# A change to a kernel

A Trainium2 kernel in Tile for eight cores. Each change is traced through the code before it is run; then its result is given, and at the end why.

## The inputs

From the reference program:

~~~python
D_MODEL = 1024
BATCH = 1
SEQ = 256
DEPTH = 2
N_MEM = 256
BLOCK_Q = 128
EPS = 1e-6
ROPE_THETA = 10000.0
DA_HEADS = 4
DA_DIM = 64
DA_QK = DA_HEADS * 2 * DA_DIM
DA_V = DA_HEADS * 2 * DA_DIM
SB_HEADS = 4
SB_DIM = 128
SB_W = SB_HEADS * SB_DIM
GD_HEADS = 4
GD_DIM = 128
GD_W = GD_HEADS * GD_DIM
GD_CONV = 4
GD_CHUNK = 64
N_BRANCH = 3
IN_SPLITS = (DA_QK, DA_QK, DA_V, SB_W, SB_W, SB_W, GD_W, GD_W, GD_W, GD_W, GD_HEADS, GD_HEADS, N_BRANCH * D_MODEL)
D_IN = 2 * DA_QK + DA_V + 3 * SB_W + 4 * GD_W + 2 * GD_HEADS + N_BRANCH * D_MODEL
X_HEADS = 4
X_DIM = 128
X_W = X_HEADS * X_DIM
D_FF_DENSE = 2816
N_EXPERTS = 8
TOP_K = 2
D_FF_EXPERT = 3584
N_DENSE_LAYERS = (DEPTH + 1) // 2
N_MOE_LAYERS = DEPTH // 2
kernel_name = 'hybrid_diff_stickbreak_deltanet_moe'
~~~

The reference program's inputs, by name, type and shape, before any split over the cores:

~~~text
x: bfloat16 [1, 256, 1024]
mem: bfloat16 [1, 256, 1024]
norm_mix: bfloat16 [2, 1024]
w_in: bfloat16 [2, 1024, 8200]
gd_conv: bfloat16 [2, 4, 1536]
lam_q1: bfloat16 [2, 64]
lam_k1: bfloat16 [2, 64]
lam_q2: bfloat16 [2, 64]
lam_k2: bfloat16 [2, 64]
da_subln: bfloat16 [2, 128]
gd_a_log: bfloat16 [2, 4]
gd_dt_bias: bfloat16 [2, 4]
gd_norm: bfloat16 [2, 128]
w_br_a: bfloat16 [2, 512, 1024]
w_br_b: bfloat16 [2, 512, 1024]
w_br_c: bfloat16 [2, 512, 1024]
w_out: bfloat16 [2, 1024, 1024]
norm_x: bfloat16 [2, 1024]
norm_mem: bfloat16 [2, 1024]
w_q_x: bfloat16 [2, 1024, 512]
w_kv_x: bfloat16 [2, 1024, 1024]
w_o_x: bfloat16 [2, 512, 1024]
norm_ffn: bfloat16 [2, 1024]
w_gate_dense: bfloat16 [1, 1024, 2816]
w_up_dense: bfloat16 [1, 1024, 2816]
w_down_dense: bfloat16 [1, 2816, 1024]
w_router: bfloat16 [1, 1024, 8]
w_gate_exp: bfloat16 [1, 8, 1024, 3584]
w_up_exp: bfloat16 [1, 8, 1024, 3584]
w_down_exp: bfloat16 [1, 8, 3584, 1024]
norm_final: bfloat16 [1024]
~~~

## The kernel

This version passes the check below. Parts that the changes do not touch are left out, as marked.

~~~python
import math
import numpy as np
import ml_dtypes
import concourse.bass as bass
import concourse.tile as tile
from concourse import mybir
BF = mybir.dt.bfloat16
F16 = mybir.dt.float16
F32 = mybir.dt.float32
I32 = mybir.dt.int32
A = mybir.AluOpType
AF = mybir.ActivationFunctionType
AX = mybir.AxisListType
ALL = ("core_a", "core_b", "hbm")
GRP = [list(range(8))]
EPS = 1e-6
NEG = -1.0e30
RS128 = 128.0 ** -0.5
def input_shard_spec():
    return {
        "w_br_a": (None, None, ALL),
        "w_br_b": (None, None, ALL),
# ... lines 23 to 36 left out
def _tables():
# ... lines 38 to 46 left out
        same = (i[:, None] // (2 * s)) == (i[None, :] // (2 * s))
# ... lines 48 to 63 left out
    C = np.zeros((128, 256), np.float32)
    S = np.zeros((128, 256), np.float32)
    for p in range(128):
        C[p] = c[:, p % 32]
        S[p] = -s[:, p % 32] if (p % 64) < 32 else s[:, p % 32]
    t["rope"] = np.concatenate([C, S], axis=1)
    t["ropeh"] = np.stack([np.concatenate([C[:, h * 128:h * 128 + 128], S[:, h * 128:h * 128 + 128]], 1) for h in range(2)]).reshape(256, 256)
    t["iota"] = np.tile(np.arange(256, dtype=np.float32)[None], (128, 1))
    t["eye8"] = np.eye(8, dtype=np.float32)
    return t
def kernel(tc, ins, outs):
    nc = tc.nc
    out = outs[0]
    pid = nc.partition_id()
# ... lines 78 to 82 left out
    def table(name, dt):
        key = (name, dt)
        if key not in tb:
            arr = tabs[name]
            if dt == BF:
                arr = arr.astype(ml_dtypes.bfloat16)
            elif dt == F16:
                arr = arr.astype(np.float16)
            tb[key] = nc.inline_tensor(np.ascontiguousarray(arr), name=f"tab_{name}_{dt.name if hasattr(dt, 'name') else dt}".replace(".", "_"))
        return tb[key]
    from contextlib import ExitStack
    es = ExitStack()
    with es:
        reg = es.enter_context(tc.sbuf_pool(name="reg", bufs=1))
        pp = es.enter_context(tc.psum_pool(name="ps", bufs=4))
        flip = [0]
        def PS(shape, dt=F32, tag=None):
            if tag is None:
                flip[0] ^= 1
                tag = "go"[flip[0]]
            return pp.tile(shape, dt, tag="ps" + tag, name="ps" + tag)
        def PG(shape, dt=F32):
            return PS(shape, dt, "g")
        def PO(shape, dt=F32):
            return PS(shape, dt, "o")
        KB = 1024
        SLOT = 24 * KB
        BYTES = {BF: 2, F16: 2, F32: 4, I32: 4}
        def R(shape, dt, name, off):
            return reg.tile(shape, dt, name=name, offset=off)
        class Area:
            def __init__(self, base, limit):
                self.base, self.cur, self.limit, self.memo = base, base, limit, {}
            def __call__(self, shape, dt, name, tag=None):
                tag = tag or name
                n = BYTES[dt]
# ... lines 119 to 128 left out
        LOW = 7 * SLOT
        TOP = LOW + 39 * KB + 768
        CT = Area(LOW, LOW + 11 * KB)
        MA = Area(LOW + 11 * KB, TOP)
        MIX = Area(5 * SLOT, 7 * SLOT)
        FFA = Area(5 * SLOT, 7 * SLOT)
        agC = MA([128, 8, 296], BF, "agC0", "agC")
        MB = Area(LOW + 11 * KB + 4736, TOP)
        AG = {"agA", "agB", "agC", "agD"}
        class _W:
            cur = MIX
        area = _W()
        def W(shape, dt, name, tag=None):
            if tag in AG and area.cur is not MB or tag == "agC":
                return MA(shape, dt, name, tag)
            return area.cur(shape, dt, name, tag)
        mm = nc.tensor.matmul
        act = nc.scalar.activation
        V = nc.vector
        G = nc.gpsimd
        nc.scalar.preload_act_table_set("natural_log_exp_and_others")
        def after(ins, prev):
            tc.add_manual_dep(ins.ins, prev.ins.name, mybir.DependencyInfo(mybir.DependencyClass.Sync, mybir.DependencyReason.DATA), reason="pace")
        pace = []
        def bulk(out, in_, depth=3):
            d = nc.sync.dma_start(out=out, in_=in_)
            if len(pace) >= depth:
                after(d, pace[-depth])
            pace.append(d)
        identb = CT([128, 128], BF, "identb")
        identh = CT([128, 128], F16, "identh")
        identf = CT([128, 128], F32, "identf")
        U = CT([128, 128], F32, "U")
# ... lines 162 to 167 left out
        onesb = CT([128, 128], BF, "onesb")
        onesf = CT([128, 256], F32, "onesf")
        onehot = CT([128, 8], F32, "onehot")
        epsc = CT([128, 1], F32, "epsc")
        onec = CT([128, 1], F32, "onec")
        cb = MA([128, 4, 128], BF, "cb")
# ... lines 174 to 177 left out
        gtc = CT([128, 24], F32, "gtc")
# ... lines 179 to 184 left out
        nexpA = MA([128, 2], F32, "nexpA")
        sgn = MA([128, 2, 2], F32, "sgn")
        dtv = MA([128, 2, 2, 2], F32, "dtv")
        gfin = CT([128, 1024], BF, "gfin")
        wr = CT([128, 8], BF, "wr")
        wrf = CT([128, 8], F32, "wrf")
        MA.memo["diag"] = (MA.cur, 3 * KB)
        XA = Area(MA.cur, MA.cur + 3 * KB)
        MA.cur += 3 * KB
        xin = R([128, 2, 1024], BF, "xin", 3 * SLOT)
        memin = R([128, 2, 1024], BF, "memin", 3 * SLOT + 4 * KB)
        memg = [R([128, 8, 256], F16, "memg%d" % l, 3 * SLOT + 8 * KB + l * 4 * KB) for l in range(2)]
        xg0 = R([128, 8, 256], F16, "xg0", 3 * SLOT + 16 * KB)
        xown = R([128, 2, 128], BF, "xown", 3 * SLOT + 20 * KB)
        S = nc.sync
        S.dma_start(out=rows[0:8, :], in_=ins["norm_mix"][0].rearrange("(a p) -> a p", p=128))
        for b in range(2):
            S.dma_start(out=xin[:, b, :], in_=ins["x"][0, b * 128:(b + 1) * 128, :])
        S.dma_start(out=cb[:], in_=table("cb", BF)[:, :].rearrange("p (a q) -> p a q", a=4))
        for s3 in (1, 0, 2):
            S.dma_start(out=rowc[s3 * 4:s3 * 4 + 4, :], in_=ins["gd_conv"][0, :, bass.ds(s3 * 512 + g * 128, 128)])
# ... lines 206 to 208 left out
        G.dma_start(out=rowb[0:16, :], in_=ins["norm_mem"][:, :].rearrange("l (a p) -> (l a) p", p=128))
        G.dma_start(out=rowb[16:18, :], in_=ins["da_subln"][:, :])
        G.dma_start(out=rowb[18:20, :], in_=ins["gd_norm"][:, :])
        G.dma_start(out=rowb[20:21, :], in_=ins["norm_mix"][1:2, bass.ds(pid * 128, 128)])
        G.dma_start(out=rowb[21:23, :], in_=ins["norm_x"][:, :])
        G.dma_start(out=rowb[23:25, :], in_=ins["norm_ffn"][:, :])
        V.tensor_copy(identb[:], cb[:, 0, :])
        mtri = cb[:, 2, :]
        V.tensor_copy(identh[:], cb[:, 0, :])
        V.tensor_copy(identf[:], cb[:, 0, :])
        V.tensor_copy(U[:], cb[:, 1, :])
        V.tensor_copy(lneg[:], cb[:, 3, :])
        win = ins["w_in"]
        lw = {}
        def load_layer_win(l, base):
            d = {}
            DM = (lambda out, in_: bulk(out, in_, 2)) if l else (lambda out, in_: nc.sync.dma_start(out=out, in_=in_))
            wgd = R([128, 4, 8, 128], BF, f"wgd{l}", base)
            wab = R([128, 8, 8], BF, f"wab{l}", base + 8 * KB)
            wv = R([128, 8, 2, 128], BF, f"wv{l}", base + 8 * KB + 128)
            wsb = R([128, 2, 8, 128], BF, f"wsb{l}", base + 12 * KB + 128)
            wda = R([128, 2, 8, 128], BF, f"wda{l}", base + 16 * KB + 128)
            wga = R([128, 3, 8, 128], BF, f"wga{l}", base + 20 * KB + 128)
            wdsw = R([128, 2, 8, 128], BF, f"wdsw{l}", base + 26 * KB + 128)
            def ld(dst, off):
                DM(out=dst, in_=win[l, :, bass.ds(off, 128)].rearrange("(k p) n -> p k n", p=128))
            for i, o in enumerate((3584, 3072)):
                ld(wgd[:, i], o + g * 128)
            if l == 0:
                nc.sync.dma_start(out=lvl[:], in_=table("lvl", F16)[:, :, :])
            DM(out=wab[:], in_=win[l, :, 5120:5128].rearrange("(k p) n -> p k n", p=128))
            ld(wgd[:, 2], 4096 + g * 128)
            ld(wsb[:, 0], 1536 + g * 128)
            ld(wsb[:, 1], 2048 + g * 128)
            if l == 0:
                nc.sync.dma_start(out=msb[:], in_=table("msb", BF)[hs, :].rearrange("p (b q) -> p b q", b=2))
            ld(wv[:, :, 0, :], 2560 + g * 128)
            ld(wv[:, :, 1, :], 1024 + g * 128)
            if l == 0:
                nc.sync.dma_start(out=rope[:], in_=table("rope", F32)[:, :])
                nc.sync.dma_start(out=mda[:], in_=table("mda", BF)[hs, :])
                for i, nme in enumerate(("lam_q1", "lam_k1", "lam_q2", "lam_k2")):
                    nc.sync.dma_start(out=lamv[:, i], in_=ins[nme][:, :].rearrange("l d -> (l d)").unsqueeze(0).to_broadcast([128, 128]).rearrange("p (l d) -> p l d", l=2))
            ld(wda[:, 0], 0 + g * 128)
            ld(wda[:, 1], 512 + g * 128)
            ld(wgd[:, 3], 4608 + g * 128)
            d.update(wgd=wgd, wab=wab, wv=wv, wsb=wsb, wda=wda, wga=wga, wdsw=wdsw, ldg=lambda: [ld(wga[:, i], 5128 + i * 1024 + pid * 128) for i in range(3)])
            return d
        def load_layer_small(l, base):
            d = {}
            DM = (lambda out, in_: bulk(out, in_, 2)) if l else (lambda out, in_: nc.sync.dma_start(out=out, in_=in_))
# ... lines 260 to 270 left out
        def load_wkv(l):
            wkv = R([128, 2, 8, 128], BF, f"wkv{l}", 4 * SLOT + 4 * KB + l * 4 * KB)
            for i in range(2):
                nc.sync.dma_start(out=wkv[:, i], in_=ins["w_kv_x"][l, :, bass.ds(i * 512 + g * 128, 128)].rearrange("(k p) n -> p k n", p=128))
            return wkv
        lw[0] = load_layer_win(0, 0)
        V.memset(onesb[:], 1.0)
        V.memset(onesf[:], 1.0)
        V.memset(epsc[:], EPS)
        V.memset(onec[:], 1.0)
# ... lines 281 to 285 left out
        S.dma_start(out=xown[:], in_=ins["x"][0, :, bass.ds(pid * 128, 128)].rearrange("(b p) d -> p b d", p=128))
        nc.sync.dma_start(out=memin[:], in_=ins["mem"][0].rearrange("(b p) d -> p b d", p=128))
        wkvs = [load_wkv(0), load_wkv(1)]
        FC = [(0, 128), (128, 128), (256, 96)]
# ... lines 290 to 294 left out
        for i, (o, n) in enumerate(FC):
            nc.sync.dma_start(out=wfd[0:n, i, :], in_=ins["w_down_dense"][0, o:o + n, :])
        S.dma_start(out=onehot[:], in_=table("eye8", F32)[bass.ds(pid, 1), :].to_broadcast([128, 8]))
        S.dma_start(out=iota[:], in_=table("iota", F32)[:, :])
        S.dma_start(out=gfin[:], in_=ins["norm_final"][:].unsqueeze(0).to_broadcast([128, 1024]))
        S.dma_start(out=wr[:], in_=ins["w_router"][0])
        for l in (1,):
            for s3 in range(3):
                S.dma_start(out=rowc[l * 12 + s3 * 4:l * 12 + s3 * 4 + 4, :], in_=ins["gd_conv"][l, :, bass.ds(s3 * 512 + g * 128, 128)])
        def moe_load(i):
            sl = [4, 3, 2, 0, 5, 6, 1][i]
            a = R([128, 8, 512], BF, f"mg{i}", sl * SLOT)
            b = R([128, 8, 512], BF, f"mu{i}", sl * SLOT + 8 * KB)
            c = R([128, 4, 1024], BF, f"md{i}", sl * SLOT + 16 * KB)
            for q in range(4):
                bulk(a[:, q * 2:q * 2 + 2], ins["w_gate_exp"][0, 0, q * 256:(q + 1) * 256, i * 512:(i + 1) * 512].rearrange("(k p) n -> p k n", p=128))
            for q in range(4):
                bulk(b[:, q * 2:q * 2 + 2], ins["w_up_exp"][0, 0, q * 256:(q + 1) * 256, i * 512:(i + 1) * 512].rearrange("(k p) n -> p k n", p=128))
            for q in range(4):
                bulk(c[:, q], ins["w_down_exp"][0, 0, i * 512 + q * 128:i * 512 + (q + 1) * 128, :])
            mg_.append(a), mu_.append(b), md_.append(c)
        mg_, mu_, md_ = [], [], []
        psg = PG([128, 8], BF)
        nc.tensor.transpose(psg[:], rows[:], identb[0:8, 0:8])
        V.tensor_copy(gt[:, 0:8], psg[:])
        def gains_conv(l):
            ps = PO([128, 24], BF)
            if l == 0:
                nc.tensor.transpose(ps[:, 0:12], rowc[0:12, :], identb[0:12, 0:12])
            else:
                nc.tensor.transpose(ps[:, 0:24], rowc[0:24, :], identb[0:24, 0:24])
            V.tensor_copy(gtc[:, l * 12:l * 12 + 12], ps[:, l * 12:l * 12 + 12])
        def gains_b():
            ps = PO([128, 25], BF)
            nc.tensor.transpose(ps[:], rowb[:], identb[0:25, 0:25])
            V.tensor_copy(gt[:, 8:33], ps[:])
        def gcol(i):
            return gt[:, i:i + 1]
        def rsqrt_act(dst, src, scale):
            act(dst, src, AF.Ln, bias=epsc[:], scale=scale)
            act(dst, dst, AF.Exp, scale=-0.5)
        def sigmoid_act(dst, yc, n=128):
            act(dst, yc, AF.Exp, scale=-1.0)
            act(dst, dst, AF.Ln, bias=onec[0:n])
            act(dst, dst, AF.Exp, scale=-1.0)
        def bcast_rstd(rtok, dst):
            ps = PS([128, 2, 128])
            for b in range(2):
                dg = W([128, 128], F32, "dg", "dg%d" % b)
                V.tensor_scalar(dg[:], identf[:], rtok[:, b:b + 1], None, op0=A.mult)
                mm(ps[:, b, :], onesf[:, 0:128], dg[:], start=True, stop=True)
            V.tensor_copy(dst[:], ps[:].rearrange("p b q -> p (b q)"))
        cnt = [0]
        def exchange(dst, src, pat, kind):
            with tc.collective(replica_groups=GRP, shared_outs=[dst], sems=1) as cc:
                (rs,) = cc.sems
                inc = cc.remote_dma_broadcast_einops(dst, src, remote_sem=rs, **{kind: pat})
                cc.wait_inc(rs, inc, acquire=[dst])
        def dt_prep():
            act(nexpA[:], alog[:, 0, :], AF.Exp)
            V.tensor_scalar(nexpA[:], nexpA[:], -1.0, None, op0=A.mult)
            for l in range(2):
                V.tensor_copy(dtv[:, l, :, 0], alog[:, 1, l:l + 1].to_broadcast([128, 2]))
        def lam_prep():
            G.tensor_tensor(lamp[:], lamv[:, 0:4:2].rearrange("p a l d -> p l a d"), lamv[:, 1:4:2].rearrange("p a l d -> p l a d"), op=A.mult)
            V.tensor_reduce(lams[:], lamp[:], axis=AX.X, op=A.add)
            act(lams[:], lams[:], AF.Exp)
            V.tensor_tensor(neglam[:], lams[:, :, 1], lams[:, :, 0], op=A.subtract)
            LI = [0.8 - 0.6 * math.exp(-0.3 * l) for l in range(2)]
            for l in range(2):
                V.tensor_scalar(neglam[:, l:l + 1], neglam[:, l:l + 1], -LI[l], None, op0=A.add)
                V.tensor_scalar(subg[:, l:l + 1], gcol(24 + l), 1.0 - LI[l], None, op0=A.mult)
        mssq = W([128, 2], F32, "mssq")
        mjunk = R([128, 1024], BF, "mjunk", 4 * SLOT)
        mrt = MA([128, 2], F32, "mrt")
        mrb = W([128, 256], F32, "mrb")
        kT = MA([128, 2, 256], F16, "kT")
        vM = MA([128, 2, 2, 128], F16, "vM")
        def mem_prep():
            for b in range(2):
                act(mjunk[:], memin[:, b, :], AF.Square, accum_out=mssq[:, b:b + 1])
            rsqrt_act(mrt[:], mssq[:], 1.0 / 1024)
            bcast_rstd(mrt, mrb)
            for k in range(8):
                ps = PO([128, 2, 128], BF)
                for b in range(2):
                    nc.tensor.transpose(ps[:, b, :], memin[:, b, k * 128:(k + 1) * 128], identb[:])
                V.tensor_scalar(memg[0][:, k, :], ps[:].rearrange("p b q -> p (b q)"), gcol(8 + k), None, op0=A.mult)
                act(memg[1][:, k, :], ps[:].rearrange("p b q -> p (b q)"), AF.Copy, scale=gcol(16 + k))
        def mem_kv(l):
            w = wkvs[l]
            ps = PS([128, 256])
            for k in range(8):
                mm(ps[:], w[:, 0, k, :], memg[l][:, k, :], start=(k == 0), stop=(k == 7))
            V.tensor_tensor(kT[:, l, :], ps[:], mrb[:], op=A.mult)
            for b in range(2):
                ps = PS([128, 128])
                for k in range(8):
                    mm(ps[:], memg[l][:, k, b * 128:(b + 1) * 128], w[:, 1, k, :], start=(k == 0), stop=(k == 7))
                act(vM[:, l, b, :], ps[:], AF.Copy, scale=mrt[:, b:b + 1])
        xs = CT([128, 256], F32, "xs")
        rt = CT([128, 2], F32, "rt")
# ... lines 397 to 401 left out
        for k in range(8):
# ... lines 403 to 405 left out
            if k in (2, 5):
                act(xg0[:, k, :], ps[:].rearrange("p b q -> p (b q)"), AF.Copy, scale=gcol(k))
            else:
                V.tensor_scalar(xg0[:, k, :], ps[:].rearrange("p b q -> p (b q)"), gcol(k), None, op0=A.mult)
        rsqrt_act(rt[:], xssq[:], 1.0 / 1024)
        bcast_rstd(rt, rb)
        gains_conv(0)
        def own_x():
            ps = PO([128, 2, 128], BF)
            for b in range(2):
                nc.tensor.transpose(ps[:, b, :], xown[:, b, :], identb[:])
            V.tensor_copy(xs[:], ps[:].rearrange("p b q -> p (b q)"))
# ... lines 418 to 421 left out
        def mixer(l, xall, fill=None, mid=None):
            w = lw[l]
            wgd, wab, wv, wsb, wda, wga, wdsw = (w[n] for n in ("wgd", "wab", "wv", "wsb", "wda", "wga", "wdsw"))
            def xgk(k):
                return xall[:, k, :]
            diag = MA([128, 12, 128], F16, "diag%d" % l, "diag")
            for s3 in (1, 0, 2):
                for j in range(4):
                    (V if j % 2 and l == 0 else G).tensor_scalar(diag[:, s3 * 4 + j, :], identh[:], gtc[:, l * 12 + s3 * 4 + j:l * 12 + s3 * 4 + j + 1], None, op0=A.mult)
            def proj(wt, pool=PO, own=False):
                ps = pool([128, 128 if own else 256])
                for k in range(8):
                    mm(ps[:], wt[:, k, :], xgk(k)[:, hs] if own else xgk(k), start=(k == 0), stop=(k == 7))
                return ps
            yc = [W([128, 256], F32, "yc%d" % i) for i in range(3)]
            sg = [W([128, 256], F32, "sc%d" % i) for i in range(3)]
            def conv(i):
                ps = proj(wgd[:, i], PG)
                V.tensor_tensor(pre[:, i, 4:260], ps[:], rb[:], op=A.mult)
                s3 = (1, 0, 2)[i]
                pc = PG([128, 256])
                for j in range(4):
                    mm(pc[:], diag[:, s3 * 4 + j, :], pre[:, i, 1 + j:257 + j], start=(j == 0), stop=(j == 3))
                V.tensor_scalar(yc[i][:], pc[:], -44.0, None, op0=A.max)
            def l2n(i):
                y = yc[i]
                V.tensor_tensor(y[:], y[:], sg[i][:], op=A.mult)
                sq = W([128, 256], BF, "sq%d" % i)
                V.tensor_tensor(sq[:], y[:], y[:], op=A.mult)
                psn = PG([128, 256])
                mm(psn[:], onesb[:], sq[:], start=True, stop=True)
                rsqrt_act(sg[i][:], psn[:], 1.0)
# ... lines 454 to 491 left out
            E = W([128, 3, 128], F32, "E")
# ... lines 493 to 499 left out
            NT = W([128, 3, 128], F16, "NT")
            V.scalar_tensor_tensor(NT[:], psG[:], -1.0, E[:], op0=A.mult, op1=A.mult)
            NTd = NT[:, 0:3:2, :]
            TT = W([128, 2, 128], F16, "TTa")
# ... lines 504 to 519 left out
            T = W([128, 2, 128], F16, "Ta")
            V.tensor_copy(T[:], pst[:])
            def ev(dst, ps):
                V.tensor_copy(dst[:, 0, :], ps[:, 0, :])
                act(dst[:, 1, :], ps[:, 1, :], AF.Copy)
            for k in range(6):
# ... lines 526 to 528 left out
                X = W([128, 2, 128], F16, "X", "X%d" % (k % 2))
# ... lines 530 to 540 left out
                if k < 5:
                    T = W([128, 2, 128], F16, "T", "T%s" % ("b" if k % 2 == 0 else "a"))
                    ev(T, psT)
                TT = W([128, 2, 128], F16, "TT", "TT%s" % ("b" if k % 2 == 0 else "a"))
# ... lines 545 to 553 left out
            AT = W([128, 3, 128], F16, "AT")
# ... lines 555 to 680 left out
            for i in range(3):
                ps = proj(wga[:, i])
                V.tensor_tensor(ga[:, i, :], ps[:], rb[:], op=A.mult)
                V.tensor_scalar(ga[:, i, :], ga[:, i, :], -44.0, None, op0=A.max)
                sigmoid_act(ga[:, i, :], ga[:, i, :])
            og = W([128, 8, 2, 128], F16, "og", "agA")
            exchange(og[:].rearrange("p r a t -> p r (a t)"), omine[:, 0:2, :].rearrange("p a t -> p (a t)"), "R p f -> S p R f", "repeat")
            ogc = W([128, 8, 128], F16, "ogc", "agD")
            exchange(ogc[:], omine[:, 2, :], "R p f -> S p R f", "repeat")
            if fill:
                fill()
            wbr = w["wbr"]
            macc = W([128, 3, 256], F32, "macc", "NTm")
            for i in range(3):
# ... lines 695 to 700 left out
            mm_ = W([128, 256], F16, "mm_")
            V.tensor_tensor(mm_[:], macc[:, 0, :], macc[:, 2, :], op=A.add)
            mg = W([128, 8, 256], F16, "mg", "agB")
            exchange(mg[:], mm_[:], "R p f -> S p R f", "repeat")
            psx = PS([128, 256])
            for k in range(8):
                mm(psx[:], w["wo"][:, k, :], mg[:, k, :], start=(k == 0), stop=(k == 7))
            V.tensor_tensor(xs[:], xs[:], psx[:], op=A.add)
        sqx = CT([128, 256], BF, "sqx")
        def send_x(gi, dt, tag):
            snd = CT([128, 132], F32, "snd" + tag, "snd")
            act(snd[:, 0:128].bitcast(dt), xs[:], AF.Copy, scale=gcol(gi))
            V.tensor_tensor(sqx[:], xs[:], xs[:], op=A.mult)
            ps = PS([128, 2])
            for b in range(2):
                mm(ps[:, b:b + 1], sqx[:, b * 128:(b + 1) * 128], onesb[:, 0:1], start=True, stop=True)
            V.memset(snd[:, 130:132], 0.0)
            V.tensor_copy(snd[:, 128:130], ps[:])
            rcv = W([128, 8, 132], F32, "rcv" + tag, "agC")
            exchange(rcv[:], snd[:], "R p f -> S p R f", "repeat")
            ss = W([128, 2], F32, "ss")
            V.tensor_reduce(ss[:], rcv[:, :, 128:130].rearrange("p r b -> p b r"), axis=AX.X, op=A.add)
            rsqrt_act(rt[:], ss[:], 1.0 / 1024)
            return rcv[:, :, 0:128].bitcast(dt)
        def xattn(l, rcv, dt):
            w = lw[l]
            psq = PS([128, 128])
            for k in range(8):
                mm(psq[:], w["wq"][:, k, :], rcv[:, k, hs], start=(k == 0), stop=(k == 7))
            qx = W([128, 128], dt, "qx%d" % l, "qx")
            V.tensor_copy(qx[:], psq[:])
            psS = PS([128, 256])
            mm(psS[:], qx[:], kT[:, l, :], start=True, stop=True)
            scl = W([128, 1], F32, "scl")
            V.tensor_scalar(scl[:], rt[:, bass.ds(half, 1)], RS128, None, op0=A.mult)
            mx = W([128, 1], F32, "mxx")
            V.tensor_reduce(mx[:], psS[:], axis=AX.X, op=A.max)
            V.scalar_tensor_tensor(mx[:], mx[:], -1.0, scl[:], op0=A.mult, op1=A.mult)
            pe = W([128, 256], F32, "pex")
            sm = W([128, 1], F32, "smx")
            act(pe[:], psS[:], AF.Exp, bias=mx[:], scale=scl[:], accum_out=sm[:])
            V.reciprocal(sm[:], sm[:])
            pn = W([128, 256], F16, "pn")
            V.tensor_scalar(pn[:], pe[:], sm[:], None, op0=A.mult)
            pst = PS([128, 2, 128], F16)
            for b in range(2):
                nc.tensor.transpose(pst[:, b, :], pn[:, b * 128:(b + 1) * 128], identh[:])
            pT = W([128, 2, 128], F16, "pT")
            V.tensor_copy(pT[:], pst[:])
            pso = PS([128, 128])
            for b in range(2):
                mm(pso[:], vM[:, l, b, :], pT[:, b, :], start=(b == 0), stop=(b == 1))
            ox = W([128, 128], F16, "ox")
            V.tensor_copy(ox[:], pso[:])
            oxg = W([128, 8, 128], F16, "oxg", "agA")
            exchange(oxg[:], ox[:], "R p f -> S p R f", "repeat")
            psx = PS([128, 2, 128])
            for h in range(4):
                mm(psx[:], w["wox"][:, h, :], oxg[:, 2 * h:2 * h + 2, :], start=(h == 0), stop=(h == 3))
            V.tensor_tensor(xs[:], xs[:], psx[:].rearrange("p b q -> p (b q)"), op=A.add)
        def ffn0(rcv):
            bcast_rstd(rt, rb)
            hid = W([128, 3, 256], BF, "hid")
            for i, (o, n) in enumerate(FC):
                pg = PS([128, 256])
                pu = PS([128, 256])
                for k in range(8):
                    mm(pg[0:n, :], wfg[:, k, o:o + n], rcv[:, k, :], start=(k == 0), stop=(k == 7))
                for k in range(8):
                    mm(pu[0:n, :], wfu[:, k, o:o + n], rcv[:, k, :], start=(k == 0), stop=(k == 7))
                gN = W([128, 256], F32, "gN", "gN%d" % (i % 2))
                uN = W([128, 256], F32, "uN", "uN%d" % (i % 2))
                V.tensor_tensor(gN[0:n, :], pg[0:n, :], rb[0:n, :], op=A.mult)
                V.tensor_scalar(gN[0:n, :], gN[0:n, :], -44.0, None, op0=A.max)
                gS = W([128, 256], F32, "gS", "gS%d" % (i % 2))
                sigmoid_act(gS[0:n, :], gN[0:n, :], n)
                V.tensor_tensor(gN[0:n, :], gN[0:n, :], gS[0:n, :], op=A.mult)
                V.tensor_tensor(uN[0:n, :], pu[0:n, :], rb[0:n, :], op=A.mult)
                V.tensor_tensor(hid[0:n, i, :], gN[0:n, :], uN[0:n, :], op=A.mult)
            part = W([128, 8, 256], BF, "part", "agB")
            for d in range(0, 8, 2):
                ps = PS([128, 2, 256])
                for dd in range(2):
                    for i, (o, n) in enumerate(FC):
                        mm(ps[:, dd, :], wfd[0:n, i, (d + dd) * 128:(d + dd + 1) * 128], hid[0:n, i, :], start=(i == 0), stop=(i == 2))
                if d % 4 == 0:
                    V.tensor_copy(part[:, d:d + 2, :], ps[:])
                else:
                    act(part[:, d:d + 2, :], ps[:], AF.Copy)
            rp = W([128, 8, 256], BF, "rp", "agA")
            exchange(rp[:], part[:], "R p S f -> S p R f", "rearrange")
            ps = PS([128, 256])
            for r in range(8):
                mm(ps[:], identb[:], rp[:, r, :], start=(r == 0), stop=(r == 7))
            V.tensor_tensor(xs[:], xs[:], ps[:], op=A.add)
        def fill0():
            own_x()
            mem_prep()
            mem_kv(0)
            mem_kv(1)
        def mid0():
            gains_b()
            lam_prep()
# ... lines 804 to 810 left out
        area.cur = XA
        rcv = send_x(29, F16, "x0")
        xattn(0, rcv, F16)
        rcv = send_x(31, F16, "f0")
        moe_load(0)
        moe_load(1)
        area.cur = FFA
        ffn0(rcv)
        moe_load(2)
        area.cur = XA
        rcv = send_x(28, BF, "m1")
        area.cur = MIX
        bcast_rstd(rt, rb)
        mixer(1, rcv)
        moe_load(3)
        area.cur = XA
# ... lines 827 to 830 left out
        area.cur = MB
# ... lines 832 to 845 left out
        for b in range(2):
            nc.tensor.transpose(pst[:, b, :], x2h[:, b * 128:(b + 1) * 128], identb[:])
        act(snd[:, 0:128].bitcast(BF), pst[:].rearrange("p b q -> p (b q)"), AF.Copy)
        rcm = W([128, 8, 148], F32, "rcm", "agC")
        exchange(rcm[:], snd[:], "R p f -> S p R f", "repeat")
        psxt = PS([128, 2, 128])
        for b in range(2):
            nc.tensor.transpose(psxt[:, b, :], xs[:, b * 128:(b + 1) * 128], identf[:])
        xtok = CT([128, 2, 128], F32, "xtok")
        act(xtok[:], psxt[:], AF.Copy)
        lg = W([128, 2, 9], F32, "lg")
        V.tensor_reduce(lg[:].rearrange("p b e -> p (b e)"), rcm[:, :, 128:146].rearrange("p r e -> p e r"), axis=AX.X, op=A.add)
        rsqrt_act(rt[:], lg[:, :, 8], 1.0 / 1024)
        lgs = W([128, 2, 8], F32, "lgs")
        V.tensor_tensor(lgs[:], lg[:, :, 0:8], rt[:].unsqueeze(2).to_broadcast([128, 2, 8]), op=A.mult)
        m8 = W([128, 2, 8], F32, "m8")
        for b in range(2):
            V.max(m8[:, b, :], lgs[:, b, :])
        le = W([128, 2, 8], F32, "le")
        V.tensor_tensor(le[:], lgs[:], onehot[:].unsqueeze(1).to_broadcast([128, 2, 8]), op=A.mult)
        l1 = W([128, 2], F32, "l1")
        V.tensor_reduce(l1[:], le[:], axis=AX.X, op=A.add)
        cw = W([128, 6, 2], F32, "cw")
        V.tensor_tensor(cw[:, 0, :], m8[:, :, 1], m8[:, :, 0], op=A.subtract)
        act(cw[:, 0, :], cw[:, 0, :], AF.Exp)
        V.tensor_scalar(cw[:, 1, :], cw[:, 0, :], 1.0, None, op0=A.add)
        V.reciprocal(cw[:, 1, :], cw[:, 1, :])
        V.tensor_tensor(cw[:, 0, :], cw[:, 0, :], cw[:, 1, :], op=A.mult)
        V.tensor_tensor(cw[:, 1, :], cw[:, 1, :], cw[:, 0, :], op=A.subtract)
        V.tensor_tensor(cw[:, 2, :], l1[:], m8[:, :, 0], op=A.is_ge)
        V.tensor_tensor(cw[:, 3, :], l1[:], m8[:, :, 1], op=A.is_ge)
        V.tensor_tensor(cw[:, 1, :], cw[:, 1, :], cw[:, 2, :], op=A.mult)
        V.tensor_tensor(cw[:, 1, :], cw[:, 1, :], cw[:, 0, :], op=A.add)
        V.tensor_tensor(cw[:, 1, :], cw[:, 1, :], cw[:, 3, :], op=A.mult)
        V.tensor_tensor(cw[:, 4, :], rt[:], cw[:, 3, :], op=A.mult)
        psp = PS([128, 4])
        sel = cw[:, 3, :]
        mm(psp[:, 0:1], U[:], sel[:, 0:1], start=True, stop=True)
        mm(psp[:, 1:2], onesf[:, 0:128], sel[:, 0:1], start=True, stop=False)
        mm(psp[:, 1:2], U[:], sel[:, 1:2], start=False, stop=True)
        mm(psp[:, 2:3], onesf[:, 0:128], sel[:, 0:1], start=True, stop=False)
        mm(psp[:, 2:3], onesf[:, 0:128], sel[:, 1:2], start=False, stop=True)
        pos = W([128, 2], F32, "pos")
        V.tensor_scalar(pos[:], psp[:, 0:2], -1.0, None, op0=A.add)
        cnti = W([128, 1], I32, "cnti")
        V.tensor_copy(cnti[:], psp[:, 2:3])
        mpart = W([128, 8, 2, 128], BF, "mpart")
        hg = W([128, 8, 128], BF, "hg")
        PwT = W([128, 2, 128], F16, "PwT")
        def moe_gather(blk):
            P = W([128, 2, 128], F16, "P")
            Pw = W([128, 2, 128], F16, "Pw")
            for b in range(2):
                V.tensor_scalar(P[:, b, :], iota[:, blk * 128:(blk + 1) * 128], pos[:, b:b + 1], cw[:, 4, b:b + 1], op0=A.is_equal, op1=A.mult)
            for kk in range(2):
                ps = PO([128, 4, 128])
                for k4 in range(4):
                    k = kk * 4 + k4
                    for b in range(2):
                        mm(ps[:, k4, :], rcm[:, k, 0:128].bitcast(BF)[:, b * 128:(b + 1) * 128], P[:, b, :], start=(b == 0), stop=(b == 1))
                (V.tensor_copy if kk == 0 else G_copy)(hg[:, kk * 4:kk * 4 + 4, :], ps[:])
            for b in range(2):
                V.tensor_scalar(Pw[:, b, :], iota[:, blk * 128:(blk + 1) * 128], pos[:, b:b + 1], cw[:, 1, b:b + 1], op0=A.is_equal, op1=A.mult)
            pst = PG([128, 2, 128], F16)
            for b in range(2):
                nc.tensor.transpose(pst[:, b, :], Pw[:, b, :], identh[:])
            V.tensor_copy(PwT[:], pst[:])
        def moe_ffn(blk, hg, PwT, C):
            hidm = W([128, 28, C], BF, "hidm")
            for i in range(7):
                pg = PO([128, 4, C])
                pu = PO([128, 4, C])
                for f in range(4):
                    for k in range(8):
                        mm(pg[:, f, :], mg_[i][:, k, f * 128:(f + 1) * 128], hg[:, k, 0:C], start=(k == 0), stop=(k == 7))
                for f in range(4):
                    for k in range(8):
                        mm(pu[:, f, :], mu_[i][:, k, f * 128:(f + 1) * 128], hg[:, k, 0:C], start=(k == 0), stop=(k == 7))
                sg = W([128, 4, C], F32, "sg", "sg%d" % (i % 2))
                act(sg[:], pg[:], AF.Silu)
                V.tensor_tensor(hidm[:, i * 4:i * 4 + 4, :], sg[:], pu[:], op=A.mult)
            psy = [PG([C, 512]), PG([C, 512])]
            for i in range(7):
                for f in range(4):
                    for n in range(2):
                        mm(psy[n][:], hidm[:, i * 4 + f, :], md_[i][:, f, n * 512:(n + 1) * 512], start=(i == 0 and f == 0), stop=(i == 6 and f == 3))
            y = W([C, 1024], BF, "y")
            V.tensor_copy(y[:, 0:512], psy[0][:])
            act(y[:, 512:1024], psy[1][:], AF.Copy)
            for n in range(2):
                for b in range(2):
                    ps = PO([128, 4, 128])
                    mm(ps[:].rearrange("p f t -> p (f t)"), PwT[0:C, b, :], y[:, n * 512:(n + 1) * 512], start=True, stop=True)
                    dst = mpart[:, n * 4:n * 4 + 4, b, :]
                    if blk == 0:
                        (V.tensor_copy if b == 0 else G_copy)(dst, ps[:])
                    else:
                        V.tensor_tensor(dst, dst, ps[:], op=A.add)
        def G_copy(o, i):
            act(o, i, AF.Copy)
        cv = nc.values_load(cnti[0:1, 0:1], min_val=0, max_val=256)
        moe_gather(0)
        with tc.If(cv > 96) as cond:
            nc.scalar.preload_act_table_set("silu_and_others")
            moe_ffn(0, hg, PwT, 128)
            with tc.If(cv > 128):
                nc.scalar.preload_act_table_set("silu_and_others")
                moe_gather(1)
                moe_ffn(1, hg, PwT, 128)
        with cond.Else():
            nc.scalar.preload_act_table_set("silu_and_others")
            moe_ffn(0, hg, PwT, 96)
        nc.scalar.preload_act_table_set("natural_log_exp_and_others")
        rpm = R([128, 8, 2, 128], BF, "rpm", 0)
        exchange(rpm[:].rearrange("p r b f -> p r (b f)"), mpart[:].rearrange("p r b f -> p r (b f)"), "R p S f -> S p R f", "rearrange")
        ps = PS([128, 256])
        for r in range(8):
            mm(ps[:], identb[:], rpm[:, r].rearrange("p b f -> p (b f)"), start=(r == 0), stop=(r == 7))
        V.tensor_tensor(xtok[:].rearrange("p b f -> p (b f)"), xtok[:].rearrange("p b f -> p (b f)"), ps[:], op=A.add)
        fs = CT([128, 132], F32, "fs", "snd")
        V.memset(fs[:, 130:132], 0.0)
        G.tensor_copy(fs[:, 0:128].bitcast(BF), xtok[:].rearrange("p b f -> p (b f)"))
        fj = W([128, 2, 128], F32, "fj")
        fss = W([128, 2], F32, "fss")
        for b in range(2):
            act(fj[:, b, :], xtok[:, b, :], AF.Square, accum_out=fss[:, b:b + 1])
        V.tensor_copy(fs[:, 128:130], fss[:])
        fr = R([128, 8, 132], F32, "fr", 8 * KB)
        exchange(fr[:], fs[:], "R p f -> S p R f", "repeat")
        V.tensor_reduce(fss[:], fr[:, :, 128:130].rearrange("p r b -> p b r"), axis=AX.X, op=A.add)
        rsqrt_act(rt[:], fss[:], 1.0 / 1024)
        fo = R([128, 2, 1024], BF, "fo", 16 * KB)
        for b in range(2):
            V.scalar_tensor_tensor(fo[:, b, :].rearrange("p (r f) -> p r f", r=8), fr[:, :, b * 64:(b + 1) * 64].bitcast(BF), rt[:, b:b + 1], gfin[:].rearrange("p (r f) -> p r f", r=8), op0=A.mult, op1=A.mult)
            nc.sync.dma_start(out=out[0, b * 128:(b + 1) * 128, :], in_=fo[:, b, :])
~~~

## The check

Each version is built for the chip and then run in the instruction-level simulator with its race detector on. The run must end, and the outputs must be finite and agree with the reference within bounds. A version can fail by a data race, a semaphore race, a deadlock, NaN or inf, wrong values, a read of memory that it has not written, or a refusal by the build. The simulator fills memory that was never written with NaN and refuses most reads of bytes that still belong to an earlier tile. Tile gives a tile its slot at its first write; tiles of one tag take their slots in the order in which the code first writes them, while other ready work may be reordered; a deadlock over slots is found when the kernel is built.

## Change 1, to the kernel above

~~~diff
--- before.py
+++ after.py
@@ -185,7 +185,7 @@
         nexpA = MA([128, 2], F32, "nexpA")
         sgn = MA([128, 2, 2], F32, "sgn")
         dtv = MA([128, 2, 2, 2], F32, "dtv")
-        gfin = CT([128, 1024], BF, "gfin")
+        gfin = CT([128, 128], BF, "gfin")
         wr = CT([128, 8], BF, "wr")
         wrf = CT([128, 8], F32, "wrf")
         MA.memo["diag"] = (MA.cur, 3 * KB)
@@ -197,6 +197,16 @@
         xg0 = R([128, 8, 256], F16, "xg0", 3 * SLOT + 16 * KB)
         xown = R([128, 2, 128], BF, "xown", 3 * SLOT + 20 * KB)
         S = nc.sync
+        V.memset(onesb[:], 1.0)
+        G.memset(identb[:], 0.0)
+        G.affine_select(out=identb[:], in_=identb[:], compare_op=A.not_equal, fill=1.0, base=0, pattern=[[-1, 128]], channel_multiplier=1)
+        V.tensor_copy(identh[:], identb[:])
+        V.tensor_copy(identf[:], identb[:])
+        def warm(n, rhs, tag=None):
+            ps = PS([128, 256], F32, tag)
+            for _ in range(n):
+                mm(ps[:, 0:rhs.shape[-1]], onesb[:], rhs, start=True, stop=True)
+        warm(40, onesb[:], "o")
         S.dma_start(out=rows[0:8, :], in_=ins["norm_mix"][0].rearrange("(a p) -> a p", p=128))
         for b in range(2):
             S.dma_start(out=xin[:, b, :], in_=ins["x"][0, b * 128:(b + 1) * 128, :])
@@ -212,10 +222,7 @@
         G.dma_start(out=rowb[20:21, :], in_=ins["norm_mix"][1:2, bass.ds(pid * 128, 128)])
         G.dma_start(out=rowb[21:23, :], in_=ins["norm_x"][:, :])
         G.dma_start(out=rowb[23:25, :], in_=ins["norm_ffn"][:, :])
-        V.tensor_copy(identb[:], cb[:, 0, :])
         mtri = cb[:, 2, :]
-        V.tensor_copy(identh[:], cb[:, 0, :])
-        V.tensor_copy(identf[:], cb[:, 0, :])
         V.tensor_copy(U[:], cb[:, 1, :])
         V.tensor_copy(lneg[:], cb[:, 3, :])
         win = ins["w_in"]
@@ -274,7 +281,6 @@
                 nc.sync.dma_start(out=wkv[:, i], in_=ins["w_kv_x"][l, :, bass.ds(i * 512 + g * 128, 128)].rearrange("(k p) n -> p k n", p=128))
             return wkv
         lw[0] = load_layer_win(0, 0)
-        V.memset(onesb[:], 1.0)
         V.memset(onesf[:], 1.0)
         V.memset(epsc[:], EPS)
         V.memset(onec[:], 1.0)
@@ -296,13 +302,13 @@
             nc.sync.dma_start(out=wfd[0:n, i, :], in_=ins["w_down_dense"][0, o:o + n, :])
         S.dma_start(out=onehot[:], in_=table("eye8", F32)[bass.ds(pid, 1), :].to_broadcast([128, 8]))
         S.dma_start(out=iota[:], in_=table("iota", F32)[:, :])
-        S.dma_start(out=gfin[:], in_=ins["norm_final"][:].unsqueeze(0).to_broadcast([128, 1024]))
+        S.dma_start(out=gfin[:], in_=ins["norm_final"][bass.ds(pid * 128, 128)].unsqueeze(0).to_broadcast([128, 128]))
         S.dma_start(out=wr[:], in_=ins["w_router"][0])
         for l in (1,):
             for s3 in range(3):
                 S.dma_start(out=rowc[l * 12 + s3 * 4:l * 12 + s3 * 4 + 4, :], in_=ins["gd_conv"][l, :, bass.ds(s3 * 512 + g * 128, 128)])
         def moe_load(i):
-            sl = [4, 3, 2, 0, 5, 6, 1][i]
+            sl = {0: 4, 1: 3, 2: 2, 3: 0, 4: 5, 5: 6, 6: 1}[i]
             a = R([128, 8, 512], BF, f"mg{i}", sl * SLOT)
             b = R([128, 8, 512], BF, f"mu{i}", sl * SLOT + 8 * KB)
             c = R([128, 4, 1024], BF, f"md{i}", sl * SLOT + 16 * KB)
@@ -312,8 +318,8 @@
                 bulk(b[:, q * 2:q * 2 + 2], ins["w_up_exp"][0, 0, q * 256:(q + 1) * 256, i * 512:(i + 1) * 512].rearrange("(k p) n -> p k n", p=128))
             for q in range(4):
                 bulk(c[:, q], ins["w_down_exp"][0, 0, i * 512 + q * 128:i * 512 + (q + 1) * 128, :])
-            mg_.append(a), mu_.append(b), md_.append(c)
-        mg_, mu_, md_ = [], [], []
+            mg_[i], mu_[i], md_[i] = a, b, c
+        mg_, mu_, md_ = {}, {}, {}
         psg = PG([128, 8], BF)
         nc.tensor.transpose(psg[:], rows[:], identb[0:8, 0:8])
         V.tensor_copy(gt[:, 0:8], psg[:])
@@ -364,7 +370,7 @@
             for l in range(2):
                 V.tensor_scalar(neglam[:, l:l + 1], neglam[:, l:l + 1], -LI[l], None, op0=A.add)
                 V.tensor_scalar(subg[:, l:l + 1], gcol(24 + l), 1.0 - LI[l], None, op0=A.mult)
-        mssq = W([128, 2], F32, "mssq")
+        mssq = W([128, 2, 2], F32, "mssq")
         mjunk = R([128, 1024], BF, "mjunk", 4 * SLOT)
         mrt = MA([128, 2], F32, "mrt")
         mrb = W([128, 256], F32, "mrb")
@@ -372,8 +378,10 @@
         vM = MA([128, 2, 2, 128], F16, "vM")
         def mem_prep():
             for b in range(2):
-                act(mjunk[:], memin[:, b, :], AF.Square, accum_out=mssq[:, b:b + 1])
-            rsqrt_act(mrt[:], mssq[:], 1.0 / 1024)
+                for c in range(2):
+                    act(mjunk[:, 0:512], memin[:, b, c * 512:(c + 1) * 512], AF.Square, accum_out=mssq[:, c, b:b + 1])
+            V.tensor_tensor(mssq[:, 0, :], mssq[:, 0, :], mssq[:, 1, :], op=A.add)
+            rsqrt_act(mrt[:], mssq[:, 0, :], 1.0 / 1024)
             bcast_rstd(mrt, mrb)
             for k in range(8):
                 ps = PO([128, 2, 128], BF)
@@ -407,9 +415,10 @@
                 act(xg0[:, k, :], ps[:].rearrange("p b q -> p (b q)"), AF.Copy, scale=gcol(k))
             else:
                 V.tensor_scalar(xg0[:, k, :], ps[:].rearrange("p b q -> p (b q)"), gcol(k), None, op0=A.mult)
+            if k == 5:
+                gains_conv(0)
         rsqrt_act(rt[:], xssq[:], 1.0 / 1024)
         bcast_rstd(rt, rb)
-        gains_conv(0)
         def own_x():
             ps = PO([128, 2, 128], BF)
             for b in range(2):
@@ -427,7 +436,7 @@
             diag = MA([128, 12, 128], F16, "diag%d" % l, "diag")
             for s3 in (1, 0, 2):
                 for j in range(4):
-                    (V if j % 2 and l == 0 else G).tensor_scalar(diag[:, s3 * 4 + j, :], identh[:], gtc[:, l * 12 + s3 * 4 + j:l * 12 + s3 * 4 + j + 1], None, op0=A.mult)
+                    (V if s3 < 2 and l == 0 else G).tensor_scalar(diag[:, s3 * 4 + j, :], identh[:], gtc[:, l * 12 + s3 * 4 + j:l * 12 + s3 * 4 + j + 1], None, op0=A.mult)
             def proj(wt, pool=PO, own=False):
                 ps = pool([128, 128 if own else 256])
                 for k in range(8):
@@ -683,12 +692,13 @@
                 V.tensor_tensor(ga[:, i, :], ps[:], rb[:], op=A.mult)
                 V.tensor_scalar(ga[:, i, :], ga[:, i, :], -44.0, None, op0=A.max)
                 sigmoid_act(ga[:, i, :], ga[:, i, :])
+            if fill:
+                fill()
             og = W([128, 8, 2, 128], F16, "og", "agA")
             exchange(og[:].rearrange("p r a t -> p r (a t)"), omine[:, 0:2, :].rearrange("p a t -> p (a t)"), "R p f -> S p R f", "repeat")
             ogc = W([128, 8, 128], F16, "ogc", "agD")
             exchange(ogc[:], omine[:, 2, :], "R p f -> S p R f", "repeat")
-            if fill:
-                fill()
+            warm(24, omine[:, 2, :])
             wbr = w["wbr"]
             macc = W([128, 3, 256], F32, "macc", "NTm")
             for i in range(3):
@@ -702,6 +712,7 @@
             V.tensor_tensor(mm_[:], macc[:, 0, :], macc[:, 2, :], op=A.add)
             mg = W([128, 8, 256], F16, "mg", "agB")
             exchange(mg[:], mm_[:], "R p f -> S p R f", "repeat")
+            warm(14, mm_[:])
             psx = PS([128, 256])
             for k in range(8):
                 mm(psx[:], w["wo"][:, k, :], mg[:, k, :], start=(k == 0), stop=(k == 7))
@@ -718,6 +729,7 @@
             V.tensor_copy(snd[:, 128:130], ps[:])
             rcv = W([128, 8, 132], F32, "rcv" + tag, "agC")
             exchange(rcv[:], snd[:], "R p f -> S p R f", "repeat")
+            warm(14, sqx[:])
             ss = W([128, 2], F32, "ss")
             V.tensor_reduce(ss[:], rcv[:, :, 128:130].rearrange("p r b -> p b r"), axis=AX.X, op=A.add)
             rsqrt_act(rt[:], ss[:], 1.0 / 1024)
@@ -754,6 +766,7 @@
             V.tensor_copy(ox[:], pso[:])
             oxg = W([128, 8, 128], F16, "oxg", "agA")
             exchange(oxg[:], ox[:], "R p f -> S p R f", "repeat")
+            warm(24, ox[:])
             psx = PS([128, 2, 128])
             for h in range(4):
                 mm(psx[:], w["wox"][:, h, :], oxg[:, 2 * h:2 * h + 2, :], start=(h == 0), stop=(h == 3))
@@ -789,6 +802,7 @@
                     act(part[:, d:d + 2, :], ps[:], AF.Copy)
             rp = W([128, 8, 256], BF, "rp", "agA")
             exchange(rp[:], part[:], "R p S f -> S p R f", "rearrange")
+            mem_kv(1)
             ps = PS([128, 256])
             for r in range(8):
                 mm(ps[:], identb[:], rp[:, r, :], start=(r == 0), stop=(r == 7))
@@ -797,7 +811,6 @@
             own_x()
             mem_prep()
             mem_kv(0)
-            mem_kv(1)
         def mid0():
             gains_b()
             lam_prep()
@@ -812,10 +825,10 @@
         rcv = send_x(29, F16, "x0")
         xattn(0, rcv, F16)
         rcv = send_x(31, F16, "f0")
-        moe_load(0)
         moe_load(1)
         area.cur = FFA
         ffn0(rcv)
+        moe_load(0)
         moe_load(2)
         area.cur = XA
         rcv = send_x(28, BF, "m1")
@@ -848,6 +861,7 @@
         act(snd[:, 0:128].bitcast(BF), pst[:].rearrange("p b q -> p (b q)"), AF.Copy)
         rcm = W([128, 8, 148], F32, "rcm", "agC")
         exchange(rcm[:], snd[:], "R p f -> S p R f", "repeat")
+        warm(24, sqx[:])
         psxt = PS([128, 2, 128])
         for b in range(2):
             nc.tensor.transpose(psxt[:, b, :], xs[:, b * 128:(b + 1) * 128], identf[:])
@@ -856,39 +870,39 @@
         lg = W([128, 2, 9], F32, "lg")
         V.tensor_reduce(lg[:].rearrange("p b e -> p (b e)"), rcm[:, :, 128:146].rearrange("p r e -> p e r"), axis=AX.X, op=A.add)
         rsqrt_act(rt[:], lg[:, :, 8], 1.0 / 1024)
-        lgs = W([128, 2, 8], F32, "lgs")
-        V.tensor_tensor(lgs[:], lg[:, :, 0:8], rt[:].unsqueeze(2).to_broadcast([128, 2, 8]), op=A.mult)
+        le = W([128, 2, 8], F32, "le")
+        V.tensor_tensor(le[:], lg[:, :, 0:8], onehot[:].unsqueeze(1).to_broadcast([128, 2, 8]), op=A.mult)
         m8 = W([128, 2, 8], F32, "m8")
         for b in range(2):
-            V.max(m8[:, b, :], lgs[:, b, :])
-        le = W([128, 2, 8], F32, "le")
-        V.tensor_tensor(le[:], lgs[:], onehot[:].unsqueeze(1).to_broadcast([128, 2, 8]), op=A.mult)
+            V.max(m8[:, b, :], lg[:, b, 0:8])
         l1 = W([128, 2], F32, "l1")
         V.tensor_reduce(l1[:], le[:], axis=AX.X, op=A.add)
         cw = W([128, 6, 2], F32, "cw")
-        V.tensor_tensor(cw[:, 0, :], m8[:, :, 1], m8[:, :, 0], op=A.subtract)
-        act(cw[:, 0, :], cw[:, 0, :], AF.Exp)
-        V.tensor_scalar(cw[:, 1, :], cw[:, 0, :], 1.0, None, op0=A.add)
-        V.reciprocal(cw[:, 1, :], cw[:, 1, :])
-        V.tensor_tensor(cw[:, 0, :], cw[:, 0, :], cw[:, 1, :], op=A.mult)
-        V.tensor_tensor(cw[:, 1, :], cw[:, 1, :], cw[:, 0, :], op=A.subtract)
-        V.tensor_tensor(cw[:, 2, :], l1[:], m8[:, :, 0], op=A.is_ge)
         V.tensor_tensor(cw[:, 3, :], l1[:], m8[:, :, 1], op=A.is_ge)
-        V.tensor_tensor(cw[:, 1, :], cw[:, 1, :], cw[:, 2, :], op=A.mult)
-        V.tensor_tensor(cw[:, 1, :], cw[:, 1, :], cw[:, 0, :], op=A.add)
-        V.tensor_tensor(cw[:, 1, :], cw[:, 1, :], cw[:, 3, :], op=A.mult)
-        V.tensor_tensor(cw[:, 4, :], rt[:], cw[:, 3, :], op=A.mult)
-        psp = PS([128, 4])
+        psp = PG([128, 4])
         sel = cw[:, 3, :]
+        mm(psp[:, 2:3], onesf[:, 0:128], sel[:, 0:1], start=True, stop=False)
+        mm(psp[:, 2:3], onesf[:, 0:128], sel[:, 1:2], start=False, stop=True)
         mm(psp[:, 0:1], U[:], sel[:, 0:1], start=True, stop=True)
         mm(psp[:, 1:2], onesf[:, 0:128], sel[:, 0:1], start=True, stop=False)
         mm(psp[:, 1:2], U[:], sel[:, 1:2], start=False, stop=True)
-        mm(psp[:, 2:3], onesf[:, 0:128], sel[:, 0:1], start=True, stop=False)
-        mm(psp[:, 2:3], onesf[:, 0:128], sel[:, 1:2], start=False, stop=True)
+        V.tensor_tensor(cw[:, 4, :], rt[:], cw[:, 3, :], op=A.mult)
+        cnti = W([128, 1], I32, "cnti")
+        V.tensor_copy(cnti[:], psp[:, 2:3])
         pos = W([128, 2], F32, "pos")
         V.tensor_scalar(pos[:], psp[:, 0:2], -1.0, None, op0=A.add)
-        cnti = W([128, 1], I32, "cnti")
-        V.tensor_copy(cnti[:], psp[:, 2:3])
+        def combine_weights():
+            V.tensor_tensor(cw[:, 0, :], m8[:, :, 1], m8[:, :, 0], op=A.subtract)
+            V.tensor_tensor(cw[:, 0, :], cw[:, 0, :], rt[:], op=A.mult)
+            act(cw[:, 0, :], cw[:, 0, :], AF.Exp)
+            V.tensor_scalar(cw[:, 1, :], cw[:, 0, :], 1.0, None, op0=A.add)
+            V.reciprocal(cw[:, 1, :], cw[:, 1, :])
+            V.tensor_tensor(cw[:, 0, :], cw[:, 0, :], cw[:, 1, :], op=A.mult)
+            V.tensor_tensor(cw[:, 1, :], cw[:, 1, :], cw[:, 0, :], op=A.subtract)
+            V.tensor_tensor(cw[:, 2, :], l1[:], m8[:, :, 0], op=A.is_ge)
+            V.tensor_tensor(cw[:, 1, :], cw[:, 1, :], cw[:, 2, :], op=A.mult)
+            V.tensor_tensor(cw[:, 1, :], cw[:, 1, :], cw[:, 0, :], op=A.add)
+            V.tensor_tensor(cw[:, 1, :], cw[:, 1, :], cw[:, 3, :], op=A.mult)
         mpart = W([128, 8, 2, 128], BF, "mpart")
         hg = W([128, 8, 128], BF, "hg")
         PwT = W([128, 2, 128], F16, "PwT")
@@ -904,6 +918,8 @@
                     for b in range(2):
                         mm(ps[:, k4, :], rcm[:, k, 0:128].bitcast(BF)[:, b * 128:(b + 1) * 128], P[:, b, :], start=(b == 0), stop=(b == 1))
                 (V.tensor_copy if kk == 0 else G_copy)(hg[:, kk * 4:kk * 4 + 4, :], ps[:])
+            if blk == 0:
+                combine_weights()
             for b in range(2):
                 V.tensor_scalar(Pw[:, b, :], iota[:, blk * 128:(blk + 1) * 128], pos[:, b:b + 1], cw[:, 1, b:b + 1], op0=A.is_equal, op1=A.mult)
             pst = PG([128, 2, 128], F16)
@@ -945,7 +961,7 @@
             act(o, i, AF.Copy)
         cv = nc.values_load(cnti[0:1, 0:1], min_val=0, max_val=256)
         moe_gather(0)
-        with tc.If(cv > 96) as cond:
+        with tc.If(cv > 96, preferred_fallthrough_block=False) as cond:
             nc.scalar.preload_act_table_set("silu_and_others")
             moe_ffn(0, hg, PwT, 128)
             with tc.If(cv > 128):
@@ -955,7 +971,7 @@
         with cond.Else():
             nc.scalar.preload_act_table_set("silu_and_others")
             moe_ffn(0, hg, PwT, 96)
-        nc.scalar.preload_act_table_set("natural_log_exp_and_others")
+        tc.keep_in_program_order(nc.scalar.preload_act_table_set("natural_log_exp_and_others"))
         rpm = R([128, 8, 2, 128], BF, "rpm", 0)
         exchange(rpm[:].rearrange("p r b f -> p r (b f)"), mpart[:].rearrange("p r b f -> p r (b f)"), "R p S f -> S p R f", "rearrange")
         ps = PS([128, 256])
@@ -964,7 +980,7 @@
         V.tensor_tensor(xtok[:].rearrange("p b f -> p (b f)"), xtok[:].rearrange("p b f -> p (b f)"), ps[:], op=A.add)
         fs = CT([128, 132], F32, "fs", "snd")
         V.memset(fs[:, 130:132], 0.0)
-        G.tensor_copy(fs[:, 0:128].bitcast(BF), xtok[:].rearrange("p b f -> p (b f)"))
+        G.tensor_tensor(fs[:, 0:128].bitcast(BF).rearrange("p (b f) -> p b f", b=2), xtok[:], gfin[:].unsqueeze(1).to_broadcast([128, 2, 128]), op=A.mult)
         fj = W([128, 2, 128], F32, "fj")
         fss = W([128, 2], F32, "fss")
         for b in range(2):
@@ -976,5 +992,10 @@
         rsqrt_act(rt[:], fss[:], 1.0 / 1024)
         fo = R([128, 2, 1024], BF, "fo", 16 * KB)
         for b in range(2):
-            V.scalar_tensor_tensor(fo[:, b, :].rearrange("p (r f) -> p r f", r=8), fr[:, :, b * 64:(b + 1) * 64].bitcast(BF), rt[:, b:b + 1], gfin[:].rearrange("p (r f) -> p r f", r=8), op0=A.mult, op1=A.mult)
+            src = fr[:, :, b * 64:(b + 1) * 64].bitcast(BF)
+            dst = fo[:, b, :].rearrange("p (r f) -> p r f", r=8)
+            if b == 0:
+                V.tensor_scalar(dst, src, rt[:, b:b + 1], None, op0=A.mult)
+            else:
+                act(dst, src, AF.Copy, scale=rt[:, b:b + 1])
             nc.sync.dma_start(out=out[0, b * 128:(b + 1) * 128, :], in_=fo[:, b, :])
~~~

### Trace

**Step 1. The hunks, in order.**
- `gfin` shrinks from 1024 to 128 columns in CT.
- `onesb`, `identb`, `identh` and `identf` are built on chip. `warm` takes PSUM tags "pso"/"psg"; the copies from `cb` go.
- The `norm_final` load becomes a slice at `pid * 128`.
- `moe_load` keys slots and lists by `i`.
- `mssq` becomes [128,2,2], and the Square sums go in halves.
- `gains_conv(0)` moves to k == 5; the `diag` engines change.
- `fill()` moves ahead of the `og` exchange; warm matmuls follow the exchanges.
- `mem_kv(1)` moves from `fill0` into `ffn0`, after the `rp` exchange. It touches `memg[1]`, `wkvs[1]`, `mrb`, `mrt`, `kT`, `vM` and three PSUM tiles.
- `moe_load(0)` moves after `ffn0`; `moe_load(1)` stays before it.
- The router uses unscaled logits, with `combine_weights` later.
- The If takes a fallthrough hint and a table load is pinned.
- The final gain moves before the last exchange.

**Step 2. On-chip identity.** Does `G.affine_select` give the identity? The value is p − j, `not_equal` keeps the 0.0 where p ≠ j, and fill 1.0 lands on the diagonal. The memset precedes it and both use SBUF. `identh` and `identf` are copied afterwards. `cb` is still loaded before the copies into `U` and `lneg`. Values agree.

**Step 3. `warm`.** Each call writes one PS tile with start and stop set, at most 256 fp32, or 1 KiB, inside one 2 KiB bank. Nothing reads the tile, so its values cannot reach an output. Its right operands `onesb`, `mm_`, `sqx` and `ox` are all written earlier. The definition of `omine` is left out, but the exchange beside the call reads the same slice.

**Step 4. Half sums and gains.** For b=0, c=0 writes `mssq[:,0,0:1]` and c=1 writes `mssq[:,1,0:1]`; b=1 does column 1. All four values exist before the add. `gtc` is written by `gains_conv(0)` before the mixer's `diag`. For l=0, s3 of 1 and 0 go to V and s3=2 to G, all SBUF. These close.

**Step 5. `moe_load(1)` against the moved read.** `memg[1]` lies at 3·SLOT+12 KiB to +16 KiB. `mu1` is placed at `sl * SLOT + 8 * KB` with sl=3, so it covers 3·SLOT+8 to +16 KiB. Its first write comes in the code before `mem_kv(1)` reads `memg[1]`. Is this a clobber? A tile gets its place at its first write, so `mu1` waits for the release of `memg[1]`. The loads behind it on the sync queue wait too. Does `mem_kv(1)` need any of those? `wkvs[1]` was loaded long before, and `ffn0` uses weights already requested. This overlap alone only delays. `wkv1`, at 4·SLOT+8 KiB, meets only `moe_load(0)`, which now comes after `ffn0`.

**Step 6. `mrb`.** `mem_kv(1)` contains `V.tensor_tensor(kT[:, l, :], ps[:], mrb[:], op=A.mult)`. Where is `mrb`? `mrb = W([128, 256], F32, "mrb")` is made with `cur = MIX`, and the first printed change of `area.cur` is the later `XA`. MIX is `Area(5 * SLOT, 7 * SLOT)`. The only printed W tile before it is `mssq`, 16 bytes; `mrt` goes to MA. The body of `__call__` is left out, so its rounding is not seen. If cursors start at `base` and bump, as the fields indicate, `mrb` begins a few bytes above 5·SLOT and takes 1024 bytes, about [16, 1040).

**Step 7. Who else uses those bytes before `mem_kv(1)`?** `FFA = Area(5 * SLOT, 7 * SLOT)` is the same range with its own cursor. `area.cur = FFA` precedes `ffn0(rcv)`. Its first line is `bcast_rstd(rt, rb)`, which makes `dg0` and `dg1`, 512 bytes each, at about [0,512) and [512,1024). Then comes `hid` of 3·256·2 = 1536 bytes, about [1024,2560). So `dg0` and `dg1` cover nearly all of `mrb`. Before the change the last reader of `mrb` was in `fill0`, long before `ffn0`. Now it is after the `rp` exchange, late in `ffn0`. `dg0`'s first write therefore needs `mrb` released, and that needs the kT multiply of `mem_kv(1)`.

**Step 8. Can `mem_kv(1)` run ahead?** Its inputs `memg[1]`, `wkvs[1]`, `mrb` are ready, and other ready work may be reordered. Its PSUM tile decides. `pp` has `bufs=4`, and `PS` alternates "g" and "o". Count the PS tiles in `ffn0`:
- 1: the `bcast_rstd` tile.
- 2 to 7: `pg`, `pu` for i = 0, 1, 2.
- 8 to 11: the loop d = 0, 2, 4, 6.
- 12: the first `ps` of `mem_kv(1)`.

Tile 12 has the tag of tiles 2, 4, 6, 8, 10. First writes of one tag keep code order, so tile 12 comes after 8 and 10, the d loop's outputs. Their matmuls read `hid`. With four slots it also needs two of these tiles released, likely tile 4, the i=1 `pg`, among them.

**Step 9. Follow that back.** Tile 4 is released after `V.tensor_tensor(gN[0:n, :], pg[0:n, :], rb[0:n, :], op=A.mult)`. This reads `rb`, written by `V.tensor_copy(dst[:], ...)` from tile 1. Tile 1 is filled by `mm(ps[:, b, :], onesf[:, 0:128], dg[:], ...)`, and `dg` cannot be written until `mrb` is released. The chain is: `dg0` → `mrb` release → kT multiply → tile 12 → tile 4 release (and `hid`) → `rb` → tile 1 → `dg0`. It closes on itself. A few bytes of alignment do not change it, since `dg0`, `dg1` and `hid` cover [0,2560) without a useful gap. The suspicion stands.

**Step 10. Remaining places, briefly.** The router compares `l1` and `m8` both unscaled, and `rt` is positive, so order is kept; `combine_weights` multiplies the difference by `rt` and fills `cw[:,1]` before `Pw` reads it. `cw[:,4]` is written before `P`. In `psp` each column finishes its group before the next opens. The final gain acts on the sent bf16 values while `fss` is taken from ungained `xtok`, so the normalisation agrees. `G` touches only SBUF there.

**Step 11. Weighing.** The slot cycle through `mrb`, the FFA tiles and the PSUM tags does not depend on timing. The `mu1` overlap by itself only delays. Values elsewhere hold. If the overlap were instead allowed to be overwritten, it would show as a read of another tile's bytes, but with slots given at first write the builder should find a deadlock first. The forecast is a deadlock at build.

Verdict before the run: it deadlocks (chance of passing: 10 in 100).

### Result

The version deadlocked.

~~~text
concourse.bass_interp.DeadlockException: Deadlock detected!
Tile mu1_1272 (needed by I-1280, InstDMACopy from kernel.py::154) is waiting for a slot of tag 'offset=81920 bytes=8192 bufs=1 align_bytes=32' of pool 'reg' (bufs=1); live tiles on the bytes of that tag's free slots: memg1_177.
Tile gN_1313 (needed by I-1315, InstTensorTensor from kernel.py::786) is waiting for a slot of tag 'offset=125440 bytes=1024 bufs=1 align_bytes=32' of pool 'reg' (bufs=1); live tiles on the bytes of that tag's free slots: mrb_321.
Tile hid_1294 (needed by I-1352, InstTensorTensor from kernel.py::792) is waiting for a slot of tag 'offset=123904 bytes=1536 bufs=1 align_bytes=32' of pool 'reg' (bufs=1); live tiles on the bytes of that tag's free slots: mrb_321.
Tile uN_1372 (needed by I-1380, InstTensorTensor from kernel.py::791) is waiting for a slot of tag 'offset=126464 bytes=1024 bufs=1 align_bytes=32' of pool 'reg' (bufs=1); all of that tag's slots are held by uN_1314.
If the tiles on a line above must be live at the same time, raise bufs= for their tag or give some of them another tag.
If tiles on the same bytes must be live at the same time, give one of them other bytes, for example with offset= or a larger ring window.
Core 0, ins I-1281, InstDMACopy from kernel.py::154 deadlocked waiting for instruction I-1278, InstDMACopy from kernel.py::154 to complete in instruction I-1281
Core 0, ins I-1282, InstDMACopy from kernel.py::154 deadlocked waiting for instruction I-1279, InstDMACopy from kernel.py::154 to complete in instruction I-1282
Core 0, ins I-1316, InstTensorScalarPtr from kernel.py::787 deadlocked waiting for instruction I-1315, InstTensorTensor from kernel.py::786 to complete in instruction I-1316
Core 0, ins I-1318, InstActivation from kernel.py::343 deadlocked waiting for instruction I-1316, InstTensorScalarPtr from kernel.py::787 to complete in instruction I-1318
[cut]
~~~

## Trying a fix

Steps 6 to 9 found the loop. The message places `mrb_321` under `hid_1294` (123904, 1536 bytes) and `gN_1313` (125440), not under `dg0`. `mem_kv(1)` needs tile 12, behind tiles 8 and 10, which read `hid`. `mu1_1272` waits behind it for `memg1_177`. `mrb` needs bytes outside FFA.

~~~diff
--- before.py
+++ after.py
@@ -374,5 +374,5 @@
         mjunk = R([128, 1024], BF, "mjunk", 4 * SLOT)
         mrt = MA([128, 2], F32, "mrt")
-        mrb = W([128, 256], F32, "mrb")
+        mrb = CT([128, 256], F32, "mrb")
         kT = MA([128, 2, 256], F16, "kT")
         vM = MA([128, 2, 2, 128], F16, "vM")
~~~

CT is disjoint from FFA, so `hid` and `gN` no longer wait for `mem_kv(1)`; its PSUM tiles then follow the d loop, and `mu1` gets `memg1` afterwards. CT gives up 1792 bytes with the smaller `gfin` and takes 1024, so its limit holds. MIX tiles made later move down. The left-out lines and the cut message could still hide a second fault, perhaps in the warm matmuls or the reordered loads. Chance of passing: 85 in 100.

The patched version passed the check.

The run confirms that moving `mrb` out of FFA cures the deadlock; the patched version was not run on a chip. "Steps 6 to 9 found the loop" is too generous: theirs closes through `dg0`, `rb` and tile 4, the real one through `hid`. `mu1` still waits for `mem_kv(1)`, so that overlap alone does not deadlock. No hunk is given up. No hunk was tested alone.

## Why change 1 failed

The rule is in the statement of the check: a tile gets its bytes at its first write, and tiles of one tag are first written in code order. Tiles placed by offset on the same bytes also keep their first writes in program order, each after the last use of the tiles written there earlier, so `hid` and `gN` wait for the last read of `mrb`. MIX and FFA are both `Area(5 * SLOT, 7 * SLOT)`. Before the change `fill0` held the last reads of `mrb` and `memg[1]`, so both were released without needing any tile of `ffn0`.

On a chip. The build stops while the instructions are being ordered, so no program exists and nothing reaches a chip.

The trace in hindsight. The forecast was right: steps 6 to 9 found the held `mrb` and the PSUM order, with a wrong first blocker.

Step 6, "about [16, 1040)", is false. `mrb` overlaps both `hid` and `gN`, which meet 2560 bytes above 5·SLOT (122880), so it starts more than 1536 and less than 2560 bytes above it. Step 7, "cover nearly all of `mrb`", is false: `dg0` and `dg1` end at 1024. For the same reason step 7's "`dg0`'s first write therefore needs `mrb` released", step 9's "`dg` cannot be written until `mrb` is released" and its chain through `rb`, tile 1 and tile 4 are false; the loop closes through `hid` and tiles 8 and 10.

Step 6 rested on left-out lines. The tile count to 12 and the tag order hold. Step 5's "This overlap alone only delays" is borne out: the patched version keeps `moe_load(1)` before `ffn0`, and it passes.

To carry over. When a read of a long-lived tile moves later, list every tile first written on its bytes before the new place, then check whether the moved work waits, through data, a slot or the write order of a tag, for anything that needs one of those tiles.
